# A change to a kernel

A Trainium2 kernel in raw Bass. Each change is traced through the code before it is run; then its result is given, and at the end why.

## The inputs

From the reference program:

~~~python
D_MODEL = 1024
BATCH = 1
SEQ = 256
DEPTH = 2
D_FF = 2816
A_HEADS = 8
A_KV_HEADS = 2
A_HEAD_DIM = 64
WINDOW = 128
A_BLOCK = 128
B_HEADS = 4
B_KEY_DIM = 128
B_VAL_DIM = 128
B_CHUNK = 64
C_HEADS = 16
C_Q_RANK = 256
C_KV_RANK = 256
C_NOPE = 64
C_ROPE = 32
C_V = 64
C_QBLOCK = 128
ROPE_THETA = 10000.0
LN_EPS = 1e-5
RMS_EPS = 1e-6
DEEPNORM_ALPHA = (2 * DEPTH) ** 0.25
DEEPNORM_BETA = (8 * DEPTH) ** -0.25
N_EVEN = (DEPTH + 1) // 2
N_ODD = DEPTH // 2
N_SUB = 3
A_Q_W = A_HEADS * A_HEAD_DIM
A_KV_W = A_KV_HEADS * A_HEAD_DIM
B_K_W = B_HEADS * B_KEY_DIM
B_V_W = B_HEADS * B_VAL_DIM
HYB_SPLITS = (A_Q_W, A_KV_W, A_KV_W, B_K_W, B_K_W, B_K_W, B_V_W, B_V_W)
HYB_IN = sum(HYB_SPLITS)
HYB_OUT = A_Q_W + B_V_W
MLA_DOWN = C_Q_RANK + C_KV_RANK + C_ROPE
F32 = jnp.float32
kernel_name = 'hybrid_swa_hgrn2_mla_macaron_deepnorm_adaln'
_drawn_inputs = setup_inputs
def setup_inputs(seed: int = 0) -> dict:
    key = jax.random.key(seed)
    ks = jax.random.split(key, 24)
    nrm = lambda k, shape, s: jax.random.normal(k, shape, F32) * s
    d = D_MODEL
    return {
        'x': nrm(ks[0], (BATCH, SEQ, d), 1.0),
        'c': nrm(ks[1], (BATCH, d), 1.0),
        'positions': jnp.broadcast_to(jnp.arange(SEQ, dtype=jnp.int32), (BATCH, SEQ)),
        'ada_w': nrm(ks[2], (DEPTH, d, N_SUB * 3 * d), 0.1 * d ** -0.5),
        'ada_b': nrm(ks[3], (DEPTH, N_SUB * 3 * d), 0.01),
        'ln_g': 1.0 + nrm(ks[4], (DEPTH, N_SUB, d), 0.01),
        'ln_b': nrm(ks[5], (DEPTH, N_SUB, d), 0.01),
        'ffn_w_gate': nrm(ks[6], (DEPTH, 2, d, D_FF), d ** -0.5),
        'ffn_w_up': nrm(ks[7], (DEPTH, 2, d, D_FF), d ** -0.5),
        'ffn_w_down': nrm(ks[8], (DEPTH, 2, D_FF, d), DEEPNORM_BETA * D_FF ** -0.5),
        'hyb_w_in': nrm(ks[9], (N_EVEN, d, HYB_IN), d ** -0.5),
        'hyb_w_out': nrm(ks[10], (N_EVEN, HYB_OUT, d), DEEPNORM_BETA * HYB_OUT ** -0.5),
        'attn_sink': nrm(ks[11], (N_EVEN, A_HEADS), 0.5),
        'hgrn_lb_logits': nrm(ks[12], (DEPTH + 1, B_K_W), 0.1),
        'hgrn_norm_w': 1.0 + nrm(ks[13], (N_EVEN, B_HEADS, B_VAL_DIM), 0.01),
        'mla_w_down': nrm(ks[14], (N_ODD, d, MLA_DOWN), d ** -0.5),
        'mla_q_norm': 1.0 + nrm(ks[15], (N_ODD, C_Q_RANK), 0.01),
        'mla_kv_norm': 1.0 + nrm(ks[16], (N_ODD, C_KV_RANK), 0.01),
        'mla_w_uq': nrm(ks[17], (N_ODD, C_Q_RANK, C_HEADS * (C_NOPE + C_ROPE)), C_Q_RANK ** -0.5),
        'mla_w_ukv': nrm(ks[18], (N_ODD, C_KV_RANK, C_HEADS * (C_NOPE + C_V)), C_KV_RANK ** -0.5),
        'mla_w_out': nrm(ks[19], (N_ODD, C_HEADS * C_V, d), DEEPNORM_BETA * (C_HEADS * C_V) ** -0.5),
    }
def setup_inputs(seed=0):
    import zlib
    import numpy as np
    out = dict(_drawn_inputs(seed))
    spreads = {}
    factors = {'ada_b': 6.899,
     'attn_sink': 8.0,
     'hgrn_lb_logits': 8.0,
     'hgrn_norm_w': 8.0,
     'mla_q_norm': 8.0,
     'mla_kv_norm': 8.0}
    for name, (base, spread) in spreads.items():
        noise = np.random.default_rng([zlib.crc32(name.encode()), seed]).standard_normal(out[name].shape)
        drawn = base * np.exp(spread * noise) if base else spread * noise
        out[name] = jnp.asarray(drawn.astype(out[name].dtype))
    for name, factor in factors.items():
        out[name] = (out[name] * factor).astype(out[name].dtype)
    return out
~~~

## The kernel

This version passes the check below. Parts that the changes do not touch are left out, as marked.

~~~python
import math
from contextlib import ExitStack
import numpy as np
import concourse.bass as bass
from concourse import mybir
F32 = mybir.dt.float32
F32R = mybir.dt.float32r
I32 = mybir.dt.int32
ALU = mybir.AluOpType
ACT = mybir.ActivationFunctionType
AX = mybir.AxisListType
P = 128
D = 1024
SEQ = 256
DFF = 2816
KD = D // P
NT = SEQ // P
CW = 256
NCH = DFF // CW
DEPTH = 2
N_SUB = 3
ALPHA = (2 * DEPTH) ** 0.25
LN_EPS = 1e-5
RMS_EPS = 1e-6
TWO_PI = (6.28125, 0.001935005187988281, 3.019916033e-07)
RING = 6
RAW = 3
SLOT = 2048
ADA_RING = 4
ADA_W = 1024
PIECES = KD * 3
def build(nc, A, out):
# ... lines 33 to 38 left out
    ALL_SLOTS = base[-1]
    ffn_units = [2 * NCH * sum(k == "ffn" for k, _, _ in subs[:s]) for s in range(len(subs) + 1)]
    with ExitStack() as ctx:
        def sb(name, shape, dt=F32):
            return ctx.enter_context(nc.sbuf_tensor(name, shape, dt))
        def sem(name):
            return ctx.enter_context(nc.semaphore(name))
# ... lines 46 to 54 left out
        arena = sb("arena", [P, 11264])
        ident = sb("ident", [P, P])
# ... lines 57 to 102 left out
        q_nat = arena[:, 2048:2816].rearrange("p (t h n) -> p t h n", t=NT, h=4)
        k_nat = arena[:, 4096:4864].rearrange("p (t h n) -> p t h n", t=NT, h=4)
# ... lines 105 to 107 left out
        mqT = arena[0:96, 4864:6912].rearrange("p (b h n) -> p b h n", b=2, h=4)
        mkT = arena[0:96, 6912:8960].rearrange("p (b h n) -> p b h n", b=2, h=4)
# ... lines 110 to 126 left out
        banks = [ctx.enter_context(nc.psum_tensor(f"bank{i}", [P, 512], F32)) for i in range(8)]
        Y = [[banks[0], banks[1]], [banks[2], banks[3]]]
        G = [banks[4], banks[5]]
        T = [banks[6], banks[7]]
# ... lines 131 to 180 left out
        proj_read = sem("proj_read")
# ... lines 182 to 189 left out
        pv_done = sem("pv_done")
        o_att = sem("o_att")
# ... lines 192 to 221 left out
        q_rot = sem("q_rot")
        qk4_tr = sem("qk4_tr")
        qk4_ready = sem("qk4_ready")
# ... lines 225 to 241 left out
        def fin_of(s, c0):
            n = c0 // 5 - 1
            return ada_plan[s][n] if 0 <= n < len(ada_plan[s]) else None
        HG = [(512, 256), (0, 512), (1280, 512), (1792, 512), (768, 512), (2304, 512), (2816, 512)]
        HG_SLOT = [0, 1, 3, 5, 7, 9, 11]
        HOUT = 13
# ... lines 248 to 265 left out
                        ("out", (3, 0)), ("out", (2, 1)), ("out", (3, 1)))
        M_SLOT = {"c": 0, "kr": 2, "uq": 3, "ukv": 4}
        MOUT = 11
        A0, P0, O0, R0 = 8, 14, 4, 2
        MLA_SCALE = 96 ** -0.5
        def mla_plan():
            yield from (("enter", 0), ("c", (0, 0)), ("enter", 1), ("c", (0, 1)), ("kr", (0, 0)), ("kr", (0, 1)),
                        ("cT", 0), ("cT", 1))
            def pieces(g):
                return [("uq", (g, 0)), ("uq", (g, 1)), ("ukv", (g, 0)), ("ukv", (g, 1))]
            yield from pieces(0)
            yield "qkT", 0
            for n in range(18):
                g = n // 4
                if g < 3:
                    yield pieces(g + 1)[n % 4]
                yield from attention_step(n, 16)
                if g < 3 and n % 4 == 3:
                    yield "qkT", g + 1
            yield "owin", 0
            yield "owin", 1
            yield from (("out", (0, 0)), ("out", (0, 1)), ("out", (1, 0)), ("out", (1, 1)), ("out", (2, 0)),
                        ("out", (3, 0)), ("out", (2, 1)), ("out", (3, 1)))
        def mla_piece(stage, m):
            g, t = m
            return {"c": 0, "kr": 2, "uq": 4 + 4 * g, "ukv": 6 + 4 * g}[stage] + t
        def mla_split(stage, m):
            g, t = m if isinstance(m, tuple) else (0, m)
            return {("c", 0): [3], ("c", 1): [4], ("kr", 1): [5], ("cT", 0): [6], ("cT", 1): [7], ("uq", 1): [8 + 2 * g],
                    ("ukv", 1): [9 + 2 * g], ("owin", 0): [16]}.get((stage, t), [17] if (stage, m) == ("out", (0, 1)) else [])
        def mla_width(n):
            return 256 if n == 2 else (768, 1024)[(n + 1) % 2] if 3 <= n < MOUT else SLOT
        def slot_size(j):
            for s, (kind, _, _) in enumerate(subs):
                if kind == "mla" and base[s] <= j < base[s + 1]:
                    return mla_width(j - base[s])
            return SLOT
        def attention_step(n, units):
            for stage, m in (("S", n), ("P", n - 1), ("V", n - 2)):
                if 0 <= m < units:
                    yield stage, m
        def dS_index(m, jj):
            return 2 * m + jj if m < 2 else (4 + m - 2 if jj == 0 else None)
        def dS_before(m):
            return (0, 2, 4, 5)[m]
        def S_last(m, jj):
            return {(0, 1): 1, (1, 1): 3, (2, 0): 2, (3, 0): 4}[m, jj]
        HSTEP = [(0, 0), (1, 1), (0, 1), (1, 0)]
        FIRST = 2 * KD
        def first_piece(a):
            v, k = divmod(a, KD)
            return k, slice(v * D, (v + 1) * D), acc[:, v * D:(v + 1) * D] if v < 2 else acc_gate0
        def gate_base(s):
            return (2, 0)[s] if s < 2 else 2 * s
        class Count:
            def __init__(self, eng, s):
                self.eng, self.s, self.n = eng, s, 0
            def __call__(self, ins):
                ins.then_inc(self.s, 1)
                self.n += 1
            def wait(self):
                self.eng.wait_ge(self.s, self.n)
        def entry_banks(s, t):
            return Y[t] if subs[s][0] == "ffn" else (G[t], T[t])
        def turned(k):
            n = k // 4 * 2 + k % 2
            return slice(n * P, (n + 1) * P)
        def ffn_walk(eng, s, body):
            body(0, 0, None)
            for first, loop in ((1, 0), (6, 1)):
                with eng.Fori(0, 2) as i:
                    body(first, i, loop)
                    body(first + 1, i, loop)
                body(first + 4, 0, None)
        block = ctx.enter_context(nc.Block())
        @block.sync
        def _(sp):
            def load(j0, i, parts):
                if not (isinstance(i, int)) or j0 >= RAW:
                    j = j0 - RAW
                    sp.wait_ge(lo_ready[j % RING], j // RING + 1 + i)
                for dst, src in parts(w_raw[:, j0 % RAW, :]):
                    sp.dma_start(dst, src).then_inc(raw_full[j0 % RAW], 16)
            def block(w, rows, cols, width):
                def parts(raw):
                    k = (rows[1] - rows[0]) // P
                    v = raw[:, 0:k * width].rearrange("p (k n) -> p k n", k=k)
                    for h in range(2):
                        yield (v[:, h * k // 2:(h + 1) * k // 2, :],
                               w[rows[0] + h * k // 2 * P:rows[0] + (h + 1) * k // 2 * P, cols:cols + width]
                               .rearrange("(k p) n -> p k n", p=P))
                return parts
            def ffn_slot(l, half, kind, c):
                def parts(raw):
                    if kind < 2:
                        v = raw.rearrange("p (k n) -> p k n", k=4)
                        for n, w in enumerate((A["ffn_w_gate"], A["ffn_w_up"])):
                            yield (v[:, :, n * CW:(n + 1) * CW],
                                   w[l, half, kind * 512:kind * 512 + 512, bass.ds(c * CW, CW)]
                                   .rearrange("(k p) n -> p k n", p=P))
                    else:
                        for q in range(2):
                            yield (raw[:, q * D:(q + 1) * D],
                                   A["ffn_w_down"][l, half, bass.ds(c * CW + q * P, P), :])
# ... lines 370 to 378 left out
                    def body(c0, i, loop):
                        for q in range(3):
                            load(base[s] + 3 * c0 + q, i, ffn_slot(l, half, q, c0 + 2 * i))
# ... lines 382 to 399 left out
                    def mixer_inputs():
                        sp.wait_ge(x_ready, 2 * s)
                        sp.dma_start(lb_logits, A["hgrn_lb_logits"].rearrange("(o a) n -> o a n", o=1)
                                     .broadcast_to([P, 3, 512])).then_inc(mix_in, 16)
                        sp.dma_start(pos_row, A["positions"].broadcast_to([P, SEQ])).then_inc(mix_in, 16)
                        with nc.allow_non_contiguous_dma(reason="256 words"):
                            sp.dma_start(pos_col[:, :], A["positions"][0].rearrange("(t p) -> p t", p=P))\
                                .then_inc(mix_in, 16)
                        sp.dma_start(sink_cols[:, :], A["attn_sink"].broadcast_to([P, 8])).then_inc(mix_in, 16)
                        sp.dma_start(norm_row, A["hgrn_norm_w"].rearrange("o h n -> o (h n)").broadcast_to([P, 512]))\
                            .then_inc(mix_in, 16)
# ... lines 411 to 423 left out
        def _(pool):
            step = Count(pool, pool_step)
            def ada_piece(s, n0, i):
                l, sub = divmod(s, N_SUB)
                a = s * PIECES + n0
                if a >= ADA_RING:
                    pool.wait_ge(acc_step, a - ADA_RING + 1 + 12 * i)
                k, v = divmod(n0, 3)
                pool.dma_start(ada_raw[:, a % ADA_RING, :],
                               ada[l, :, k + 4 * i, sub * 3 * D + v * D:sub * 3 * D + (v + 1) * D])\
                    .then_inc(ada_full[a % ADA_RING], 16)
            def acc_start(s):
                if s == 1:
                    pool.wait_ge(ada_cols, 1)
                else:
                    pool.wait_ge(ada_gate, gate_base(s))
                nc.gpsimd.memset(acc, 0.0).then_inc(acc_init, 1)
                pool.wait_ge(acc_init, s + 1)
                l, sub = divmod(s, N_SUB)
                pool.dma_start(acc[0:1, :], A["ada_b"][l:l + 1, sub * 3 * D:(sub + 1) * 3 * D])\
                    .then_inc(acc_bias, 16)
# ... lines 445 to 483 left out
            for s, (kind, _, _) in enumerate(subs):
# ... lines 485 to 492 left out
                if kind == "hyb":
                    pool.wait_ge(y_ready, 2 * s)
                    F, B = tri[:, 0, 0, :], tri[:, 1, 0, :]
# ... lines 496 to 531 left out
                    for stage, m in hybrid_plan():
                        if stage == "proj" and m[0] in (2, 3):
                            (g, t), d = m, m[0] - 2
                            pool.wait_ge(proj_read, 2 * g + t + 1)
                            step(nc.gpsimd.tensor_tensor(hf[:, d, t, :], hf[:, d, t, :], lb_rows[:, 1, :], ALU.mult))
                            step.wait()
                            nc.gpsimd.tensor_tensor(hf[:, d, t, :], hf[:, d, t, :], lb_rows[:, 0, :], ALU.add)\
                                .then_inc(f_ready, 1)
                        elif stage == "proj" and m[0] == 6:
                            pool.wait_ge(proj_read, 2 * m[0] + m[1] + 1)
                            nc.gpsimd.tensor_tensor(hg_gate[:, m[1], :], hg_gate[:, m[1], :], norm_row, ALU.mult)\
                                .then_inc(gate_mul, 1)
# ... lines 544 to 564 left out
                if kind == "mla":
# ... lines 566 to 569 left out
                    def rotate(x, t, done, outs):
                        h = x.shape[1]
                        cos, sin = (rot[:, v, t:t + 1, :].broadcast_to([P, h, 16]) for v in range(2))
                        a, b = x[:, :, 0:16], x[:, :, 16:32]
                        for n, (u, v) in enumerate(((a, cos), (b, sin), (a, sin), (b, cos))):
                            step(nc.gpsimd.tensor_tensor(rp[:, n, 0:h, :], u, v, ALU.mult))
                        step.wait()
                        for out in outs:
                            nc.gpsimd.tensor_tensor(out[:, :, 0:16], rp[:, 0, 0:h, :], rp[:, 1, 0:h, :], ALU.subtract)
                            op = nc.gpsimd.tensor_tensor(out[:, :, 16:32], rp[:, 2, 0:h, :], rp[:, 3, 0:h, :], ALU.add)
                        op.then_inc(done, 1)
                    for stage, m in mla_plan():
                        if stage == "c":
                            t = m[1]
                            pool.wait_ge(ms_ready, R0 + t + 1)
                            nc.gpsimd.tensor_tensor(rms[:, 2 * t:2 * t + 2], ssq[:, 2 * t:2 * t + 2],
                                                    neg_half[:, 0:1].broadcast_to([P, 2]), ALU.pow).then_inc(rms_ready, 1)
                        elif stage == "kr":
                            t = m[1]
                            if t == 0:
                                pool.wait_ge(rot_ready, 1)
                            pool.wait_ge(proj_read, P0 + mla_piece(stage, m) + 1)
                            if t == 1:
                                pool.wait_ge(kr_done, 1)
                            rotate(kr_nat[:, t:t + 1, :], t, kr_done, [k_nat[:, t, h:h + 1, 64:96] for h in range(4)])
                        elif stage == "uq":
                            g, t = m
                            pool.wait_ge(proj_read, P0 + mla_piece(stage, m) + 1)
                            if g == 0 and t == 0:
                                pool.wait_ge(kr_done, 2)
                            else:
                                pool.wait_ge(q_rot, 2 * g + t)
                            x_rope = q_nat[:, t, :, 64:96]
                            rotate(x_rope, t, q_rot, [x_rope])
                ln_tail(s)
        @block.scalar
        def _(act):
            def split_hi(j0, i):
                if isinstance(i, int) and j0 >= ALL_SLOTS:
                    return
                act.wait_ge(raw_full[j0 % RAW], 32 * (j0 // RAW + 1 + RING // RAW * i))
                if j0 >= RING:
                    act.wait_ge(slot_used, j0 - RING + 1 + RING * i)
                n = slot_size(j0)
                nc.scalar.activation(w_hi[:, j0 % RING, 0:n], w_raw[:, j0 % RAW, 0:n], ACT.Copy).then_inc(hi_ready, 1)
            def enter(s, t, between=None):
                u = 2 * s + t
                act.wait_ge(n_tr, 2 * u + 1)
# ... lines 618 to 634 left out
            def attention_exp(m):
                act.wait_ge(s_max, m + 1)
                if m >= 4:
                    act.wait_ge(o_att, m - 3)
                for a in range(2):
                    op = nc.scalar.activation(win_s[:, m % 2, a, :], win_s[:, m % 2, a, :], ACT.Exp,
                                              bias=neg_max[:, m % 2, a:a + 1], accum_out=den[:, m % 4, a:a + 1])
                op.then_inc(s_exp, 1)
            def gate_half(s, half, bank):
                w = 0.5 if subs[s][0] == "ffn" else 1.0
                act.wait_ge(ada_gate, gate_base(s) + 2 - half)
                nc.scalar.activation(gate_row[:, s % 3, half * 512:half * 512 + 512], bank[:, :], ACT.Copy,
                                     bias=w, scale=w).then_inc(gate_ready, 1)
# ... lines 648 to 653 left out
            for s, (kind, _, _) in enumerate(subs):
                if kind == "ffn":
                    def silu(t, u):
                        act.wait_ge(gu_done, u + 1)
                        nc.scalar.activation(sg[:, t, :], G[t][:, 0:CW], ACT.Silu).then_inc(silu_done, 1)
                    def take_hi(t, u):
                        act.wait_ge(hid_tr, u + 1)
                        nc.scalar.activation(fT_hi[:, t, :], T[t][:, 0:CW], ACT.Copy).then_inc(fT_hi_ready, 1)
# ... lines 662 to 691 left out
                if kind == "mla":
                    for stage, m in mla_plan():
                        if stage == "enter":
                            enter(s, m)
                            if m == 1:
                                act.wait_ge(angle_ready, 1)
                                nc.scalar.activation(rot[:, :, :, :], angle[:, :, :, :], ACT.Sin).then_inc(rot_ready, 1)
                        elif stage == "c":
                            t = m[1]
                            act.wait_ge(proj_done, P0 + t + 1)
                            nc.scalar.activation(c_tmp[:, t, :], banks[t][:, :], ACT.Square).then_inc(sq_ready, 1)
                        elif stage == "cT":
                            act.wait_ge(c_tr, m + 1)
                            for k in range(4):
                                op = nc.scalar.activation(c_tmp[:, m, k * P:(k + 1) * P], banks[6 + m][:, k * P:(k + 1) * P],
# ... lines 707 to 710 left out
                                                 c_tmp[:, m, :].rearrange("p (k n) -> p k n", k=4), ACT.Copy)\
                                .then_inc(c_hi, 1)
                        elif stage == "uq":
                            g, t = m
                            act.wait_ge(proj_done, P0 + mla_piece(stage, m) + 1)
                            if g > 0:
                                act.wait_ge(qk4_tr, 2 * g)
                            nc.scalar.activation(q_nat[:, t, :, :], banks[t][:, 0:384].rearrange("p (h n) -> p h n", h=4),
                                                 ACT.Copy, scale=MLA_SCALE).then_inc(proj_read, 1)
                        elif stage == "ukv":
                            g, t = m
                            act.wait_ge(proj_done, P0 + mla_piece(stage, m) + 1)
                            kv = banks[t][:, :].rearrange("p (h n) -> p h n", h=4)
                            nc.scalar.activation(k_nat[:, t, :, 0:64], kv[:, :, 0:64], ACT.Copy)
                            nc.scalar.activation(v_nat[:, g % 2, t, :].rearrange("p (h n) -> p h n", h=4), kv[:, :, 64:128],
                                                 ACT.Copy).then_inc(proj_read, 1)
                        elif stage == "S":
                            b = m % 2
                            act.wait_ge(s_max, A0 + m + 1)
                            if m >= 2:
                                act.wait_ge(p_tr, A0 + m - 1)
                            if m >= 4:
                                act.wait_ge(o_att, A0 + m - 3)
                            if m == 0:
                                act.wait_ge(cT_ready, 2)
# ... lines 736 to 739 left out
                        elif stage == "V":
                            g, t, p = m // 4, m % 4 // 2, m % 2
                            act.wait_ge(pv_done, A0 + m + 1)
                            act.wait_ge(rden_ready, m + 1)
                            for a in range(2):
# ... lines 745 to 757 left out
                if kind == "hyb":
                    for stage, m in hybrid_plan():
# ... lines 760 to 766 left out
                        elif stage == "proj":
# ... lines 768 to 783 left out
                            else:
                                if t == 0:
                                    act.wait_ge(f_ready, 4)
                                op = nc.scalar.activation(hg_gate[:, t, :], b[:, :], ACT.Silu)
                            op.then_inc(proj_read, 1)
                            if 2 * g + t >= 1:
                                split_hi(base[s] + 2 * g + t + 2, 0)
# ... lines 791 to 797 left out
                        elif stage == "P":
                            act.wait_ge(p_tr, m + 1)
                            if m >= 2:
                                act.wait_ge(pv_done, m - 1)
                            nc.scalar.activation(win_pT[:, m % 2, :], banks[6][:, :], ACT.Copy).then_inc(pT_ready, 1)
                        elif stage == "owin":
# ... lines 804 to 842 left out
        def _(dve):
            step = Count(dve, dve_step)
            def split_lo(j0, i):
                if isinstance(i, int) and j0 >= ALL_SLOTS:
                    return
                dve.wait_ge(hi_ready, j0 + 1 + RING * i)
                n = slot_size(j0)
                nc.vector.tensor_tensor(w_lo[:, j0 % RING, 0:n], w_raw[:, j0 % RAW, 0:n],
                                        w_hi[:, j0 % RING, 0:n].bitcast(F32), ALU.subtract)\
                    .then_inc(lo_ready[j0 % RING], 1)
            def ada_piece(s, n0, i):
                a = s * PIECES + n0
                k, v = divmod(n0, 3)
                dve.wait_ge(ada_full[a % ADA_RING], 16 * ((a - FIRST) // ADA_RING + 1 + 3 * i))
                if n0 == 0:
                    dve.wait_ge(acc_bias, 16 * s)
                if a > 2:
                    dve.wait_ge(acc_step, a - 2 + 12 * i)
                nc.vector.scalar_tensor_tensor(out=acc[:, v * D:(v + 1) * D], in0=ada_raw[:, a % ADA_RING, :],
                                               scalar=cond[:, 1, bass.ds(k + 4 * i, 1)], in1=acc[:, v * D:(v + 1) * D],
                                               op0=ALU.mult, op1=ALU.add).then_inc(acc_step, 1)
            def enter(s, t, between=None):
                u = 2 * s + t
                dve.wait_ge(n_tr, 2 * u + 2)
# ... lines 867 to 877 left out
                for half in range(2):
                    dve.wait_ge(h_hi_ready, 2 * u + half + 1)
                    ks = slice(4 * half, 4 * half + 4)
                    nc.vector.tensor_tensor(hT_lo[:, ks, t * P:(t + 1) * P],
                                            scratch[:, half * 512:half * 512 + 512].rearrange("p (k n) -> p k n", k=4),
                                            hT_hi[:, ks, t * P:(t + 1) * P].bitcast(F32), ALU.subtract)\
                        .then_inc(h_ready, 1)
            def mods(s, bank):
                dve.wait_ge(ada_cols, s + 1)
                if s == 0:
# ... lines 888 to 928 left out
            def hybrid(s):
                for stage, m in hybrid_plan():
# ... lines 931 to 979 left out
                    elif stage == "V":
# ... lines 981 to 985 left out
                        step(nc.vector.reciprocal(rden[:, b, :], den[:, b, :]))
                        dve.wait_ge(pv_done, m + 1)
                        step.wait()
                        for a in range(2):
# ... lines 990 to 1057 left out
            def mla(s):
                for stage, m in mla_plan():
# ... lines 1060 to 1083 left out
                                step.wait()
                            step(nc.vector.tensor_scalar(angle[:, 0, :, :], angle[:, 0, :, :], math.pi / 2, None, ALU.add))
                            step.wait()
                            pi = float(np.float32(3.1415925))
                            nc.vector.tensor_scalar(angle[:, :, :, :], angle[:, :, :, :], pi, -pi, ALU.min, ALU.max)\
                                .then_inc(angle_ready, 1)
                    elif stage == "c":
                        t = m[1]
                        dve.wait_ge(sq_ready, R0 + t + 1)
                        c2 = slice(2 * t, 2 * t + 2)
                        step(nc.vector.tensor_reduce(ssq[:, c2], c_tmp[:, t, :].rearrange("p (v n) -> p v n", v=2),
                                                     AX.X, ALU.add))
                        step.wait()
                        nc.vector.tensor_scalar(ssq[:, c2], ssq[:, c2], 1.0 / 256, RMS_EPS, ALU.mult, ALU.add)\
                            .then_inc(ms_ready, 1)
                        dve.wait_ge(rms_ready, R0 + t + 1)
                        for v in range(2):
                            c = slice(v * 256, v * 256 + 256)
                            op = nc.vector.tensor_scalar(c_nat[:, t, c], banks[t][:, c], rms[:, 2 * t + v:2 * t + v + 1],
                                                         None, ALU.mult)
                        op.then_inc(proj_read, 1)
                    elif stage == "kr":
                        t = m[1]
                        dve.wait_ge(proj_done, P0 + 2 + t + 1)
                        nc.vector.tensor_copy(kr_nat[:, t, :], banks[2 + t][:, 0:32]).then_inc(proj_read, 1)
                    elif stage == "cT":
                        dve.wait_ge(c_hi, m + 1)
                        hi = hT_hi[:, 0:4, m * P:(m + 1) * P]
                        nc.vector.tensor_tensor(hT_lo[:, 0:4, m * P:(m + 1) * P],
                                                c_tmp[:, m, :].rearrange("p (k n) -> p k n", k=4), hi.bitcast(F32),
                                                ALU.subtract).then_inc(cT_ready, 1)
                    elif stage == "qkT":
                        for t in range(NT):
                            for n, dst in enumerate((mqT, mkT)):
                                bank = banks[(6, 7, 0, 1)[2 * t + n]]
                                dve.wait_ge(qk4_tr, 2 * m + t + 1)
                                nc.vector.tensor_copy(dst[:, m % 2, :, t * P:(t + 1) * P],
                                                      bank[0:96, :].rearrange("p (h n) -> p h n", h=4))\
                                    .then_inc(qk4_ready, 1)
                    elif stage == "S":
                        b = m % 2
                        dve.wait_ge(s_done, A0 + m + 1)
                        if m >= 2:
                            dve.wait_ge(s_exp, A0 + m - 1)
                        nc.vector.tensor_reduce(neg_max[:, b, :], banks[2 + b][:, :].rearrange("p (a n) -> p a n", a=2),
                                                AX.X, ALU.max, negate=True).then_inc(s_max, 1)
                    elif stage == "P":
                        dve.wait_ge(p_tr, A0 + m + 1)
                        if m >= 2:
                            dve.wait_ge(pv_done, A0 + m - 1)
                        nc.vector.tensor_copy(mpT[:, m % 2, :], banks[4][:, :]).then_inc(pT_ready, 1)
                        dve.wait_ge(s_exp, A0 + m + 1)
                        if m >= 4:
                            dve.wait_ge(o_att, A0 + m - 3)
                        nc.vector.reciprocal(rden[:, m % 4, :], den[:, m % 4, :]).then_inc(rden_ready, 1)
                    elif stage == "owin":
                        for half in range(2):
                            out_lo(O0 + 2 * m + half, 4 * half, banks[(6, 7, 2, 3)[2 * m + half]], m)
                    for n in mla_split(stage, m):
                        split_lo(base[s] + n, 0)
            def out_lo(n, k0, bank, t):
                dve.wait_ge(o_hi, n + 1)
                hi = hT_hi[:, k0:k0 + 4, t * P:(t + 1) * P]
                nc.vector.tensor_tensor(hT_lo[:, k0:k0 + 4, t * P:(t + 1) * P],
                                        bank[:, :].rearrange("p (k n) -> p k n", k=4), hi.bitcast(F32),
                                        ALU.subtract).then_inc(o_ready, 1)
# ... lines 1150 to 1179 left out
                    def hidden(t, u):
                        dve.wait_ge(silu_done, u + 1)
                        nc.vector.tensor_tensor(hid[:, t, :], sg[:, t, :], G[t][:, CW:2 * CW], ALU.mult)\
                            .then_inc(hid_ready, 1)
                    def take_lo(t, u):
                        dve.wait_ge(fT_hi_ready, u + 1)
                        nc.vector.tensor_tensor(fT_lo[:, t, :], T[t][:, 0:CW], fT_hi[:, t, :].bitcast(F32),
                                                ALU.subtract).then_inc(fT_ready, 1)
# ... lines 1188 to 1230 left out
        def _(pe):
            def ada_cols_of(s, bank):
                for v in range(2):
                    pe.wait_ge(acc_step, (s + 1) * PIECES if s > 0 else (v + 1) * KD)
                    for k in range(KD):
                        mm = nc.tensor.matmul(bank[:, v * KD + k:v * KD + k + 1],
                                              acc[:, v * D + k * P:v * D + (k + 1) * P], ones[:, 0:1],
                                              start=True, stop=True)
                mm.then_inc(ada_cols, 1)
            def ada_gate_of(s, half, bank):
                part = (acc_gate0 if s == 0 else acc[:, 2 * D:3 * D])[:, half * 512:half * 512 + 512]
                mm = nc.tensor.matmul(bank[:, :], ones[:, :], part,
                                      start=True, stop=True)
                mm.then_inc(ada_gate, 1)
            def enter(s, t):
                if s > 0:
                    pe.wait_ge(n_ready, 2 * (s - 1) + t + 1)
                for bank, ks in zip(entry_banks(s, t), ((0, 1, 4, 5), (2, 3, 6, 7))):
                    for k in ks:
                        mm = nc.tensor.transpose(bank[:, turned(k)], x[:, t, k * P:(k + 1) * P], ident[:, :])
                    mm.then_inc(n_tr, 1)
            def product(dst, a_hi, a_lo, b_hi, b_lo, start, stop, before=None):
                mm = nc.tensor.matmul(dst, a_hi, b_hi, start=start, stop=False)
                if before is not None:
                    mm.then_inc(before, 1)
                nc.tensor.matmul(dst, a_lo, b_hi, start=False, stop=False)
                return nc.tensor.matmul(dst, a_hi, b_lo, start=False, stop=stop)
            def slot_wait(j0, i):
                pe.wait_ge(lo_ready[j0 % RING], j0 // RING + 1 + i)
# ... lines 1260 to 1278 left out
            def mla(s):
                for stage, m in mla_plan():
                    if stage == "enter":
                        enter(s, m)
                    elif stage in M_SLOT:
                        g, t = m
                        piece = mla_piece(stage, m)
                        width, tiles = {"c": (512, KD), "kr": (32, KD), "uq": (384, 2), "ukv": (512, 2)}[stage]
                        k0 = 2 if stage == "ukv" else 0
                        bank = banks[t + (2 if stage == "kr" else 0)]
                        if stage == "uq":
                            if g == 0:
                                pe.wait_ge(cT_ready, t + 1)
                            else:
                                pe.wait_ge(qk4_ready, 4 * g)
                            pe.wait_ge(proj_read, P0 + piece - (0 if g == 0 else 1))
                        elif stage == "ukv":
                            pe.wait_ge(proj_read, P0 + piece - 1)
                        per = min(tiles, SLOT // width)
                        for k in range(tiles):
                            if stage == "c" and k % 4 == 0:
                                pe.wait_ge(h_ready, 2 * (2 * s + t) + k // 4 + 1)
                            j0 = base[s] + M_SLOT[stage] + 2 * g + k // per
                            if t == 0 and k % per == 0:
# ... lines 1303 to 1310 left out
                        if t == 1:
                            pe.wait_ge(proj_done, P0 + piece + 1)
                            pe.sem_inc(slot_used, 1)
                    elif stage == "cT":
                        pe.wait_ge(proj_read, P0 + 4)
                        for k in range(4):
                            mm = nc.tensor.transpose(banks[6 + m][:, k * P:(k + 1) * P], c_nat[:, m, k * P:(k + 1) * P],
                                                     ident[:, :])
                        mm.then_inc(c_tr, 1)
                    elif stage == "qkT":
                        pe.wait_ge(q_rot, 2 * m + 2)
                        pe.wait_ge(kr_done, 2)
                        pe.wait_ge(proj_read, P0 + mla_piece("ukv", (m, 1)) + 1)
                        for t in range(NT):
                            if t == 0 and m > 0:
                                pe.wait_ge(qk4_ready, 4 * m)
                            for n, src in enumerate((q_nat, k_nat)):
                                bank = banks[(6, 7, 0, 1)[2 * t + n]]
                                for h in range(4):
                                    mm = nc.tensor.transpose(bank[0:96, h * P:(h + 1) * P], src[:, t, h, :], ident[:, :])
                            mm.then_inc(qk4_tr, 1)
                    elif stage == "S":
                        g, t, p = m // 4, m % 4 // 2, m % 2
                        if m % 4 == 0:
                            pe.wait_ge(qk4_ready, 4 * g + 4)
                        if m >= 2:
                            pe.wait_ge(s_exp, A0 + m - 1)
                        for a in range(2):
                            h = 2 * p + a
# ... lines 1340 to 1343 left out
                    elif stage == "P":
                        pe.wait_ge(s_exp, A0 + m + 1)
                        if m > 0:
                            pe.wait_ge(pT_ready, A0 + m)
                        for a in range(2):
                            for kt in range(NT):
# ... lines 1350 to 1353 left out
                    elif stage == "V":
                        g, t, p = m // 4, m % 4 // 2, m % 2
                        pe.wait_ge(pT_ready, A0 + m + 1)
                        if m > 0:
                            pe.wait_ge(o_att, A0 + m)
                        for a in range(2):
                            h = 2 * p + a
                            for kt in range(NT):
                                c = (2 * a + kt) * P
                                mm = nc.tensor.matmul(banks[5][:, a * 64:a * 64 + 64], mpT[:, m % 2, c:c + P],
                                                      v_nat[:, g % 2, kt, h * 64:h * 64 + 64],
                                                      start=kt == 0, stop=kt == 1)
                        mm.then_inc(pv_done, 1)
                    elif stage == "owin":
                        pe.wait_ge(o_att, A0 + 16)
                        for half in range(2):
                            for k in range(4):
# ... lines 1371 to 1376 left out
            def hybrid(s):
                for stage, m in hybrid_plan():
                    if stage == "enter":
                        enter(s, m)
                    elif stage == "proj":
                        g, t = m
                        width = HG[g][1]
                        if g > 0:
                            pe.wait_ge(proj_read, 2 * g + t - 1)
                        per = SLOT // width
                        for k in range(KD):
# ... lines 1388 to 1402 left out
                    elif stage == "qk":
                        pe.wait_ge(proj_read, 4)
                        for n in range(2):
                            for q in range(2):
# ... lines 1407 to 1438 left out
                    elif stage == "V":
# ... lines 1440 to 1443 left out
                        for a in range(2):
                            for kt in range(NT):
                                c = (2 * a + kt) * P
                                mm = nc.tensor.matmul(banks[7][:, a * 64:a * 64 + 64], win_pT[:, m % 2, c:c + P],
                                                      va[:, kt, p // 2 * 64:p // 2 * 64 + 64],
                                                      start=kt == 0, stop=kt == 1)
                        mm.then_inc(pv_done, 1)
                    elif stage == "owin":
                        pe.wait_ge(o_att, 8)
                        pe.wait_ge(proj_read, 14)
                        for k in range(4):
                            mm = nc.tensor.transpose(banks[m][:, k * P:(k + 1) * P], o_win[:, m, k * P:(k + 1) * P],
# ... lines 1456 to 1558 left out
                    def turn(t, c0, i, frees_slot=False):
                        pe.wait_ge(hid_ready, ffn_units[s] + 2 * c0 + 4 * i + t + 1)
                        for q in range(2):
                            mm = nc.tensor.transpose(T[t][:, q * P:(q + 1) * P], hid[:, t, q * P:(q + 1) * P],
                                                     ident[:, :])
                            if q == 0 and frees_slot:
                                mm.then_inc(slot_used, 1)
                        mm.then_inc(hid_tr, 1)
# ... lines 1567 to 1637 left out
_INS = ["x", "c", "positions", "ada_w", "ada_b", "ln_g", "ln_b", "ffn_w_gate", "ffn_w_up", "ffn_w_down",
        "hyb_w_in", "hyb_w_out", "attn_sink", "hgrn_lb_logits", "hgrn_norm_w", "mla_w_down", "mla_q_norm",
        "mla_kv_norm", "mla_w_uq", "mla_w_ukv", "mla_w_out"]
def kernel(**inputs):
# ... lines 1642 to 1647 left out
    for name in _INS:
        a = _np.ascontiguousarray(inputs[name])
        arrays[f"in_{name}_dram"] = a
        aps[name] = nc.dram_tensor(f"in_{name}_dram", a.shape, _mybir.dt.from_np(a.dtype), kind="ExternalInput").ap()
    out = nc.dram_tensor("out_0_dram", (1, SEQ, D), F32, kind="ExternalOutput").ap()
# ... lines 1653 to 1656 left out
~~~

## The check

Each version is built for the chip and then run in the instruction-level simulator with its race detector on. The run must end, and the outputs must be finite and agree with the reference within bounds. A version can fail by a data race, a semaphore race, a deadlock, NaN or inf, wrong values, a read of memory that it has not written, or a refusal by the build. The simulator fills memory that was never written with NaN and refuses most reads of bytes that still belong to an earlier tile. The race detector takes semaphore waits and drains, with what follows from them, as order. Queue order serves between TensorE's matmuls and transposes, except in the row-tile case below; on another engine it does not order a compute instruction's write after an earlier compute instruction's read, whatever the distance. It also counts as data races, when nothing orders them, two engines on one PSUM bank and 32-partition quadrant, reads included; two matmuls from different row tiles of one tiling mode into one bank and quadrant; and two Pool instructions in which different Q7 cores both read or both write the same 16 partitions, the cores being counted from each operand's start partition. A wait on an engine's compute instruction covers its earlier compute instructions. Most reads of SBUF or PSUM bytes last written under another tensor's name are refused, padding included.

## Change 1, to the kernel above

~~~diff
--- before.py
+++ after.py
@@ -269,29 +269,29 @@
         A0, P0, O0, R0 = 8, 14, 4, 2
         MLA_SCALE = 96 ** -0.5
         def mla_plan():
-            yield from (("enter", 0), ("c", (0, 0)), ("enter", 1), ("c", (0, 1)), ("kr", (0, 0)), ("kr", (0, 1)),
-                        ("cT", 0), ("cT", 1))
-            def pieces(g):
-                return [("uq", (g, 0)), ("uq", (g, 1)), ("ukv", (g, 0)), ("ukv", (g, 1))]
-            yield from pieces(0)
-            yield "qkT", 0
+            yield from (("enter", 0), ("c", (0, 0)), ("enter", 1), ("c", (0, 1)), ("cn", 0), ("cn", 1),
+                        ("kr", (0, 0)), ("kr", (0, 1)), ("cT", 0), ("cT", 1))
+            yield from (("uq", (0, 0)), ("ukv", (0, 0)), ("uq", (0, 1)), ("qkT", (0, 0)), ("ukv", (0, 1)),
+                        ("qkT", (0, 1)))
             for n in range(18):
-                g = n // 4
+                g, q = divmod(n, 4)
                 if g < 3:
-                    yield pieces(g + 1)[n % 4]
+                    yield from ((("uq", (g + 1, 0)),), (("ukv", (g + 1, 0)),),
+                                (("uq", (g + 1, 1)), ("ukv", (g + 1, 1))),
+                                (("qkT", (g + 1, 0)), ("qkT", (g + 1, 1))))[q]
                 yield from attention_step(n, 16)
-                if g < 3 and n % 4 == 3:
-                    yield "qkT", g + 1
             yield "owin", 0
             yield "owin", 1
             yield from (("out", (0, 0)), ("out", (0, 1)), ("out", (1, 0)), ("out", (1, 1)), ("out", (2, 0)),
                         ("out", (3, 0)), ("out", (2, 1)), ("out", (3, 1)))
         def mla_piece(stage, m):
             g, t = m
-            return {"c": 0, "kr": 2, "uq": 4 + 4 * g, "ukv": 6 + 4 * g}[stage] + t
+            return {"c": t, "kr": 2 + t, "uq": 4 + 4 * g + 2 * t, "ukv": 5 + 4 * g + 2 * t}[stage]
+        def mla_bank(stage, t):
+            return banks[{"c": t, "kr": 2 + t, "uq": 0, "ukv": 1}[stage]]
         def mla_split(stage, m):
             g, t = m if isinstance(m, tuple) else (0, m)
-            return {("c", 0): [3], ("c", 1): [4], ("kr", 1): [5], ("cT", 0): [6], ("cT", 1): [7], ("uq", 1): [8 + 2 * g],
+            return {("cn", 0): [3], ("cn", 1): [4], ("kr", 1): [5], ("cT", 0): [6], ("cT", 1): [7], ("uq", 1): [8 + 2 * g],
                     ("ukv", 1): [9 + 2 * g], ("owin", 0): [16]}.get((stage, t), [17] if (stage, m) == ("out", (0, 1)) else [])
         def mla_width(n):
             return 256 if n == 2 else (768, 1024)[(n + 1) % 2] if 3 <= n < MOUT else SLOT
@@ -579,8 +579,8 @@
                             op = nc.gpsimd.tensor_tensor(out[:, :, 16:32], rp[:, 2, 0:h, :], rp[:, 3, 0:h, :], ALU.add)
                         op.then_inc(done, 1)
                     for stage, m in mla_plan():
-                        if stage == "c":
-                            t = m[1]
+                        if stage == "cn":
+                            t = m
                             pool.wait_ge(ms_ready, R0 + t + 1)
                             nc.gpsimd.tensor_tensor(rms[:, 2 * t:2 * t + 2], ssq[:, 2 * t:2 * t + 2],
                                                     neg_half[:, 0:1].broadcast_to([P, 2]), ALU.pow).then_inc(rms_ready, 1)
@@ -696,8 +696,8 @@
                             if m == 1:
                                 act.wait_ge(angle_ready, 1)
                                 nc.scalar.activation(rot[:, :, :, :], angle[:, :, :, :], ACT.Sin).then_inc(rot_ready, 1)
-                        elif stage == "c":
-                            t = m[1]
+                        elif stage == "cn":
+                            t = m
                             act.wait_ge(proj_done, P0 + t + 1)
                             nc.scalar.activation(c_tmp[:, t, :], banks[t][:, :], ACT.Square).then_inc(sq_ready, 1)
                         elif stage == "cT":
@@ -714,13 +714,13 @@
                             g, t = m
                             act.wait_ge(proj_done, P0 + mla_piece(stage, m) + 1)
                             if g > 0:
-                                act.wait_ge(qk4_tr, 2 * g)
-                            nc.scalar.activation(q_nat[:, t, :, :], banks[t][:, 0:384].rearrange("p (h n) -> p h n", h=4),
+                                act.wait_ge(qk4_tr, 2 * (g - 1) + t + 1)
+                            nc.scalar.activation(q_nat[:, t, :, :], mla_bank(stage, t)[:, 0:384].rearrange("p (h n) -> p h n", h=4),
                                                  ACT.Copy, scale=MLA_SCALE).then_inc(proj_read, 1)
                         elif stage == "ukv":
                             g, t = m
                             act.wait_ge(proj_done, P0 + mla_piece(stage, m) + 1)
-                            kv = banks[t][:, :].rearrange("p (h n) -> p h n", h=4)
+                            kv = mla_bank(stage, t)[:, :].rearrange("p (h n) -> p h n", h=4)
                             nc.scalar.activation(k_nat[:, t, :, 0:64], kv[:, :, 0:64], ACT.Copy)
                             nc.scalar.activation(v_nat[:, g % 2, t, :].rearrange("p (h n) -> p h n", h=4), kv[:, :, 64:128],
                                                  ACT.Copy).then_inc(proj_read, 1)
@@ -1087,8 +1087,8 @@
                             pi = float(np.float32(3.1415925))
                             nc.vector.tensor_scalar(angle[:, :, :, :], angle[:, :, :, :], pi, -pi, ALU.min, ALU.max)\
                                 .then_inc(angle_ready, 1)
-                    elif stage == "c":
-                        t = m[1]
+                    elif stage == "cn":
+                        t = m
                         dve.wait_ge(sq_ready, R0 + t + 1)
                         c2 = slice(2 * t, 2 * t + 2)
                         step(nc.vector.tensor_reduce(ssq[:, c2], c_tmp[:, t, :].rearrange("p (v n) -> p v n", v=2),
@@ -1113,13 +1113,12 @@
                                                 c_tmp[:, m, :].rearrange("p (k n) -> p k n", k=4), hi.bitcast(F32),
                                                 ALU.subtract).then_inc(cT_ready, 1)
                     elif stage == "qkT":
-                        for t in range(NT):
-                            for n, dst in enumerate((mqT, mkT)):
-                                bank = banks[(6, 7, 0, 1)[2 * t + n]]
-                                dve.wait_ge(qk4_tr, 2 * m + t + 1)
-                                nc.vector.tensor_copy(dst[:, m % 2, :, t * P:(t + 1) * P],
-                                                      bank[0:96, :].rearrange("p (h n) -> p h n", h=4))\
-                                    .then_inc(qk4_ready, 1)
+                        g, t = m
+                        dve.wait_ge(qk4_tr, 2 * g + t + 1)
+                        for dst, bank in ((mqT, banks[6]), (mkT, banks[7])):
+                            nc.vector.tensor_copy(dst[:, g % 2, :, t * P:(t + 1) * P],
+                                                  bank[0:96, :].rearrange("p (h n) -> p h n", h=4))\
+                                .then_inc(qk4_ready, 1)
                     elif stage == "S":
                         b = m % 2
                         dve.wait_ge(s_done, A0 + m + 1)
@@ -1285,15 +1284,11 @@
                         piece = mla_piece(stage, m)
                         width, tiles = {"c": (512, KD), "kr": (32, KD), "uq": (384, 2), "ukv": (512, 2)}[stage]
                         k0 = 2 if stage == "ukv" else 0
-                        bank = banks[t + (2 if stage == "kr" else 0)]
-                        if stage == "uq":
+                        bank = mla_bank(stage, t)
+                        if stage in ("uq", "ukv"):
                             if g == 0:
                                 pe.wait_ge(cT_ready, t + 1)
-                            else:
-                                pe.wait_ge(qk4_ready, 4 * g)
-                            pe.wait_ge(proj_read, P0 + piece - (0 if g == 0 else 1))
-                        elif stage == "ukv":
-                            pe.wait_ge(proj_read, P0 + piece - 1)
+                            pe.wait_ge(proj_read, P0 + max(piece - 1, 4))
                         per = min(tiles, SLOT // width)
                         for k in range(tiles):
                             if stage == "c" and k % 4 == 0:
@@ -1318,17 +1313,16 @@
                                                      ident[:, :])
                         mm.then_inc(c_tr, 1)
                     elif stage == "qkT":
-                        pe.wait_ge(q_rot, 2 * m + 2)
+                        g, t = m
+                        pe.wait_ge(q_rot, 2 * g + t + 1)
                         pe.wait_ge(kr_done, 2)
-                        pe.wait_ge(proj_read, P0 + mla_piece("ukv", (m, 1)) + 1)
-                        for t in range(NT):
-                            if t == 0 and m > 0:
-                                pe.wait_ge(qk4_ready, 4 * m)
-                            for n, src in enumerate((q_nat, k_nat)):
-                                bank = banks[(6, 7, 0, 1)[2 * t + n]]
-                                for h in range(4):
-                                    mm = nc.tensor.transpose(bank[0:96, h * P:(h + 1) * P], src[:, t, h, :], ident[:, :])
-                            mm.then_inc(qk4_tr, 1)
+                        pe.wait_ge(proj_read, P0 + mla_piece("ukv", m) + 1)
+                        if 2 * g + t > 0:
+                            pe.wait_ge(qk4_ready, 2 * (2 * g + t))
+                        for bank, src in ((banks[6], q_nat), (banks[7], k_nat)):
+                            for h in range(4):
+                                mm = nc.tensor.transpose(bank[0:96, h * P:(h + 1) * P], src[:, t, h, :], ident[:, :])
+                        mm.then_inc(qk4_tr, 1)
                     elif stage == "S":
                         g, t, p = m // 4, m % 4 // 2, m % 2
                         if m % 4 == 0:
~~~

### Trace

1. Inventory, in the diff's order.
- `mla_plan`: new stage `cn` after both `c` pieces. `uq` and `ukv` pieces are interleaved by row tile, `qkT` becomes one stage per (g, t), and the group g+1 pieces other than uq(g+1,0) move to other n.
- `mla_piece`: numbering is now uq = 4+4g+2t, ukv = 5+4g+2t (semaphores `proj_done`, `proj_read`).
- `mla_bank`: uq uses bank 0, ukv bank 1, c banks 0/1, kr banks 2/3.
- `mla_split`: slots 3 and 4 hang on `cn`.
- Pool, scalar, vector: the `c` bodies move to `cn` (`rms`, `ssq`, `c_tmp`, `c_nat`).
- Scalar uq: waits `qk4_tr` at 2(g-1)+t+1. Scalar uq and ukv read `mla_bank`.
- Vector qkT: banks 6/7 only, one `qk4_tr` wait, writes `mqT`/`mkT`.
- PE pieces: wait `proj_read` at P0+max(piece-1, 4).
- PE qkT: per-tile waits on `q_rot`, `proj_read`, `qk4_ready`, with banks 6/7.

2. Does the piece numbering follow issue order? The prologue issues c0, c1, kr0, kr1, uq00, ukv00, uq01, ukv01, which are pieces 0 to 7. Group 1 issues uq(1,0)=8 at n=0, ukv(1,0)=9 at n=1, uq(1,1)=10 and ukv(1,1)=11 at n=2. The last group is 16..19 at n=8..10. The counts are consecutive, so the thresholds match their producers.

3. Banks 0 and 1. uq00 waits `proj_read` P0+4: both `c_nat` reads and both kr copies are done. ukv00 waits P0+max(4,4)=P0+4, enough for bank 1, whose last reader was `cn` 1. uq01 (piece 6) waits P0+5, the read of piece 4 from bank 0. ukv01 (7) waits P0+6, the read of piece 5 from bank 1. Piece 8 waits P0+7, the read of piece 6. Each bank is released by `pe.wait_ge(proj_read, P0 + max(piece - 1, 4))`.

4. Banks 6 and 7. The cT results there are read by the scalar engine before its uq stage. qkT(0,0) waits `proj_read` P0+6, a scalar increment made later than those reads. The next qkT waits `qk4_ready` at 2·(2g+t): 2 for (0,1), 4 for (1,0), 14 for (3,1). The vector engine adds two per stage, so both copies of the preceding stage are complete.

5. `q_nat` and `k_nat` reuse. Scalar uq(1,0) waits `qk4_tr` 1 and uq(1,1) waits 2. These are the transposes of the same tile of group 0, and the increment sits on the last k_nat transpose. ukv(g,t) comes later on the scalar queue than uq(g,t) with that wait met, so `k_nat[:, t, :, 0:64]` is covered too. Pool rotation of (g,t) waits for its own uq read, and PE waits `q_rot` 2g+t+1. This part is ordered.

6. `mqT`/`mkT`, two group buffers. qkT(g+1, ·) at n=4g+3 writes half (g+1)%2, last read by S(4g-1), issued at n=4g-1. For g=1, that is S(3) at n=3 against a write at n=7, and qkT's transposes follow S(3) in TensorE order. S(4g+4) waits `qk4_ready` 4(g+1)+4, all copies of its group. No hazard.

7. `cn` moved behind enter 1. The scalar Square of tile 0 now waits only for `proj_done` P0+1 after enter 1 and the Sin. Does `c_tmp` share bytes with `scratch`, which the vector engine may still read for tile 1? The definition of `c_tmp` and parts of enter and mla are left out. This stays unresolved and carries no verdict.

8. `v_nat[:, g % 2, t, :]`, also two group buffers. Which V reads remain when ukv(g+1, 0) rewrites the half of group g-1? `attention_step` yields V(n-2), so the last V of group g-1, V(4g-1), is yielded at n=4g+1. The new plan puts `("ukv", (g + 1, 0))` at q=1, which is n=4g+1, and the pieces are yielded before `attention_step(n, 16)`.
- g=0, n=1: ukv(1,0) writes half 1, not yet used. Fine.
- g=1, n=5: ukv(2,0) writes half 2%2=0, tile 0. The same trip then yields S(5), P(4), V(3). V(3) has g=3//4=0, p=1, and reads `v_nat[:, 0, kt, h*64...]` for h=2,3 and kt=0,1.
- The old plan had ukv(2,0) at n=6, after V(3) on PE, so `proj_done` for that piece followed V(3).

9. Is there any wait that orders the scalar write and the V(3) read? Scalar ukv(2,0) is piece 13. It waits `proj_done` P0+14, set by a PE matmul issued before V(3), then writes all 256 columns of tile 0 of half 0. Its preceding scalar work at n=4 ends with V(2), so nothing there waits for `pv_done` of V(3).

Correction on the PE side: uq(2,0) is piece 4+8=12 and ukv(2,0) piece 5+8=13, as used here. PE at n=5 runs the ukv matmuls (wait `proj_read` P0+12) and S(5) (`s_exp` A0+4). P(4) waits `s_exp` A0+5 and `pT_ready` A0+4, and V(3) waits `pT_ready` A0+4 and `o_att` A0+3. S(4)'s exp and V(2)'s output are n=4 scalar work, ahead of ukv(2,0) on that queue. `pT_ready` A0+4 comes from the vector engine's P(3) copy, also n=4 work. None of these reaches `proj_read` P0+14.

The write and the read are therefore unordered both ways, on overlapping bytes (kt=0, columns 128 to 255). Even if the write happened to land first, group 2's values would be used in head group 0. The Trainium skill's overview page calls unsynchronised concurrent access by two engines to one memory a real hazard.

10. Does it repeat? At g=2, n=9, ukv(3,0) writes half 1 while V(7) (group 1) is still to be issued on PE. ukv(g+1,1) at n=4g+2 comes after V(4g-1) on PE, so tile 1 is safe.

11. Could the run stop earlier? At n=0..4 no PE wait needs a later increment. uq(1,0) needs `qk4_tr` 1, from the prologue, and the split stages keep slots 8+2g and 9+2g in order after uq(g,1) and ukv(g,1). No cycle shows.

12. Weighing. The unordered pair on `v_nat` half 0 is present on every schedule, since no semaphore chain joins scalar ukv(2,0) and PE V(3). Wrong attention values would be the consequence where the write wins, but the race detector meets the pair first. The `c_tmp` question is only possible and would fall in the same class. The forecast is a data race.

Verdict before the run: it fails with a data race (chance of passing: 4 in 100).

### Result

The version failed with a data race.

~~~text
RaceCondition: Single-core race (core 0)
WRITE(arena) without proper synchronization with prior op READ(arena) which is PE instruction #3666, but this WRITE is only synchronized with PE instructions through #3659.
Prior Instruction I-8949 :  PE Matmult wait:S[o_att]>=11 out=[dt.float32@bank5_set:[[512, 128], [1, 64]]] in=[dt.float32@arena_set+128:[[11264, 128], [1, 64]], dt.float32@gate_row_set+512:[[3072, 128], [1, 128]]] start_tensor_calc=True stop_tensor_calc=False tile_size=(128, 128) tile_position=(0, 0) 
Current Instruction I-3023 : ACT Activation out=[dt.float32@arena_set:[[11264, 128], [1, 256]]] in=[dt.float32@bank1_set+64:[[512, 128], [128, 4], [1, 64]], 0, 1, 0] func=ActivationFunctionType.Copy  update:S[proj_read]++1
~~~

## Trying a fix

Steps 8 and 9 found it. I-3023 is scalar `ukv` (2,0): 256 arena columns from 0, read out of `bank1`. I-8949 is V(3), waiting `o_att` 11 = A0+3, reading h=2 at column 128. The write has PE only through #3659, short of #3666.

~~~diff
--- before.py
+++ after.py
@@ -723,4 +723,6 @@
                             kv = mla_bank(stage, t)[:, :].rearrange("p (h n) -> p h n", h=4)
                             nc.scalar.activation(k_nat[:, t, :, 0:64], kv[:, :, 0:64], ACT.Copy)
+                            if g >= 2:
+                                act.wait_ge(pv_done, A0 + 4 * (g - 1))
                             nc.scalar.activation(v_nat[:, g % 2, t, :].rearrange("p (h n) -> p h n", h=4), kv[:, :, 64:128],
                                                  ACT.Copy).then_inc(proj_read, 1)
~~~

A0+4 for group 2 and A0+8 for group 3 are the increments of V(3) and V(7), the last readers of each half. The risk is deadlock: scalar now waits at n=5 for V(3), issued later in that trip. PE needs only `s_exp` A0+5, `pT_ready` A0+4 and `o_att` A0+3, all from n=4 work, so no cycle shows. A later hidden fault in left-out lines remains possible. Chance of passing: 88 in 100.

The patched version passed the check.

The pass bears out the cause and shows no second fault; nothing was run on a chip. The patch cures the race and keeps the plan, at n=9 too. It gives up overlap: scalar S(5) queues behind V(3). Yielding ukv(g+1,0) at q=2 is another place. The forecast's "PE needs only" is false: ukv(2,0) matmuls also wait `proj_read` P0+12, from n=2 work.

## Why change 1 failed

By the check's text, a write needs order after another engine's earlier read, from waits or drains and what follows from them. Before the change the plan supplied it: ukv(2,0) stood at n=6, so its `proj_done` followed V(3) on PE. A run on a chip could use wrong values: no semaphore in the code orders the two, and the Trainium skill's overview page calls such unsynchronised access a real hazard.

The trace in hindsight. Steps 8 and 9 decided it and hold when recounted: pieces 12 and 13, the scalar wait at P0+14, the PE wait at P0+12. Step 7 rested on left-out lines for `c_tmp` and reached no finding. The patched version keeps `cn` behind enter 1 and passes, which settles that doubt for the simulator only. The repeat in step 10 follows from the same arithmetic, but the failing run stopped before it. The patched version keeps ukv(3,0) at n=9 and has it wait `pv_done` A0+8, and its run reports no race there.

To carry over. When a plan moves a producer earlier, find the last reader of each buffer it rewrites, here the lagging V(n-2), and check that a wait, or a chain of waits and queue positions, puts the write after that reader.
